# A change to a kernel

A Trainium2 kernel in raw Bass. Each change is traced through the code before it is run; then its result is given, and at the end why.

## The inputs

From the reference program:

~~~python
D_MODEL = 1024
BATCH = 1
SEQ = 256
DEPTH = 1
POOL_WINDOWS = (2, 4, 8, 16)
POOL_GROUPS = len(POOL_WINDOWS)
POOL_WIDTH = D_MODEL // 2
POOL_GROUP_DIM = POOL_WIDTH // POOL_GROUPS
ATTN_HEADS = 8
HEAD_DIM = 64
ATTN_WIDTH = ATTN_HEADS * HEAD_DIM
MOBA_BLOCK = 256
MOBA_TOPK = 3
MOBA_Q_CHUNK = 64
ROPE_THETA = 500000.0
ROT_DIM = HEAD_DIM // 4
N_BRANCHES = 2
IN_PROJ_WIDTH = POOL_WIDTH + 3 * ATTN_WIDTH + N_BRANCHES * D_MODEL
PEER_HEADS = 8
PEER_NKEYS = 128
PEER_EXPERTS = PEER_NKEYS * PEER_NKEYS
PEER_QDIM = 256
PEER_HALF = PEER_QDIM // 2
PEER_TOPK = 16
PEER_TOKEN_CHUNK = 128
EPS = 1e-6
NEG = -1e30
CHUNK = 64
N_HEADS_A = 8
N_HEADS_B = 8
D_A = N_HEADS_A * HEAD_DIM
D_B = N_HEADS_B * HEAD_DIM
D_MIX = D_A + D_B
N_LEFT_CHUNKS = 8
BAND_CHUNKS = N_LEFT_CHUNKS + 1
REL_CLIP = 128
Q_BLOCK = 128
D_FF = 2816
CONV_WIDTH = 3
LN_EPS = 1e-5
DEEPNORM_ALPHA = (2.0 * DEPTH) ** 0.25
DEEPNORM_BETA = (8.0 * DEPTH) ** -0.25
PROJ_COLS = 3 * D_A + N_HEADS_A + 3 * D_B
def setup_inputs(seed=0):
    out = dict(first_inputs(seed))
    for name, value in second_inputs(seed + 1).items():
        if name != "x":
            out[name + "_2"] = value
    return out
def setup_inputs(seed=0):
    import zlib
    import numpy as np
    out = dict(_drawn_inputs(seed))
    spreads = {}
    factors = {'b_ada': 4.549,
     'norm_mix_g': 8.0,
     'pool_scale': 3.049,
     'norm_ffn_g': 18.483,
     'norm_final_g': 2.731,
     'b_forget_2': 37.784,
     'rel_bias_2': 3.541,
     'ln1_b_2': 2.828,
     'conv_b_2': 6.493,
     'ln2_b_2': 2.839}
    for name, (base, spread) in spreads.items():
        noise = np.random.default_rng([zlib.crc32(name.encode()), seed]).standard_normal(out[name].shape)
        drawn = base * np.exp(spread * noise) if base else spread * noise
        out[name] = __import__('jax').numpy.asarray(drawn.astype(out[name].dtype))
    for name, factor in factors.items():
        out[name] = (out[name] * factor).astype(out[name].dtype)
    return out
~~~

## The kernel

This version passes the check below. Parts that the changes do not touch are left out, as marked.

~~~python
from collections import deque
from contextlib import ExitStack
import numpy as np
import concourse.bass as bass
from concourse import mybir
F32 = mybir.dt.float32
F32R = mybir.dt.float32r
U32 = mybir.dt.uint32
ALU = mybir.AluOpType
ACT = mybir.ActivationFunctionType
AX = mybir.AxisListType
P = 128
T = 256
D = 1024
KD = D // P
SLOT = 4096
NSLOT = 6
NW = 4
# ... lines 19 to 38 left out
def chunk_table():
    first = [("ada", 0, 0), ("ada", 2, 1), ("in", 0, 4), ("ada", 1, 2), ("ada", 3, 3), ("in", 1, 0), ("in", 2, 2),
             ("in", 3, 3), ("ada", 4, 1), ("ada", 6, 4), ("in", 4, 0), ("ada", 5, 1), ("in", 5, 2), ("ada", 7, 1),
             ("in", 6, 3), ("ada", 8, 1), ("br", 0, 0), ("ada", 9, 1), ("in", 7, 2), ("ada", 10, 1), ("br", 1, 3),
             ("ada", 11, 1), ("out", 0, 2), ("out", 1, 1), ("keys", 0, 0), ("q", 1, 6), ("q", 0, 3), ("q", 2, 7), ("q", 3, 4)]
# ... lines 44 to 46 left out
    quarters = {"ada": 0, "in": 4, "br": 4, "out": 4, "keys": 0, "q": 0, "in2": 4, "out2": 4, "up": 4, "down": 4}
    return [(kind, i, slot, 2 if (kind, i) == ("down", 5) else quarters[kind])
            for kind, i, slot in chunks], len(first)
CHUNKS, N_FIRST = chunk_table()
USED = ("ada", "in", "br", "out", "keys", "q", "in2", "out2", "up", "down")
QUARTERS = [(kind, i, slot, z) for kind, i, slot, nq in sorted(CHUNKS, key=lambda c: (USED.index(c[0]), c[1])) for z in range(nq)]
QUARTER = {(kind, i, z): q for q, (kind, i, _, z) in enumerate(QUARTERS)}
# ... lines 54 to 59 stand in the diff
ROUTE_STEPS = 16
STEPS_AHEAD = 22
# ... lines 62 to 69 stand in the diff
        had[b] = n
    return out
ROW_BUFS = row_buffers()
def batch_behind(n):
    return next(i for i, (b0, _) in enumerate(BATCHES) if b0 > n)
def query_plan():
# ... lines 76 to 78 left out
    for m in range(16 * (8 - EARLY_HEADS)):
        pieces.setdefault(row(m), []).append((EARLY_HEADS + m // 16, m % 16))
    for h in range(EARLY_HEADS, 8):
# ... lines 82 to 106 left out
class Mark:
    def __init__(self, sem, step=1):
        self.sem, self.step, self.n, self.at, self.settled = sem, step, 0, {}, False
    def put(self, name):
        self.n += self.step
        assert self.at.get(name, self.n) == self.n, name
        assert self.settled == (name in self.at), name
        self.at[name] = self.n
        return self.sem, self.step
    def of(self, name):
# ... lines 117 to 119 left out
class Engine:
    def __init__(self, e):
        self.e, self.passed = e, {}
    def wait_ge(self, mark, name):
        n = mark.of(name)
        if self.passed.get(mark.sem.name, 0) < n:
            self.passed[mark.sem.name] = n
            self.e.wait_ge(mark.sem, n)
# ... lines 128 to 130 left out
class Banks:
    def __init__(self, where):
        self.free, self.where = [(b, ()) for b in range(8)], where
    def take(self, pe, name):
        b, events = self.free.pop(0)
        self.where[name] = b
# ... lines 137 to 139 left out
    def give(self, name, mark, event, *more):
        self.free.append((self.where[name], ((mark, event), *more)))
def build(nc, x_in, c_in, consts, bands_in, bmask_in, cols, relb, rows, w_ada, w_in, w_pool, w_br, w_out, w_q, keysT, uv, w_in2, w_f2,
          w_out2, w_up, w_down, out):
    with ExitStack() as ctx:
        def sb(name, shape, dt=F32):
            return ctx.enter_context(nc.sbuf_tensor(name, shape, dt))
        def sem(name):
            return ctx.enter_context(nc.semaphore(name))
# ... lines 149 to 156 left out
        h_sb = sb("h_sb", [P, KD, T])
# ... lines 158 to 162 left out
        area = sb("area", [P, 6 * 1024])
# ... lines 164 to 166 left out
        prob = sb("prob", [P, 4, 384])
# ... lines 168 to 173 left out
        mod = sb("mod", [P, 48])
# ... lines 175 to 177 left out
        ps = [ctx.enter_context(nc.psum_tensor(f"ps{i}", [P, 512], F32)) for i in range(8)]
# ... lines 179 to 181 left out
        def C(name):
            a, b = COLS_AT[name]
            return cl[:, a:b]
# ... lines 185 to 188 left out
        slots = [ring[:, i * SLOT:(i + 1) * SLOT] for i in range(NW)] + [util[:, 0:SLOT], util[:, SLOT:2 * SLOT]]
# ... lines 190 to 193 left out
        def quarter(q):
# ... lines 195 to 212 left out
        A3 = area[:, :].rearrange("p (g j t) -> p g j t", g=6, j=4)
        qT, kT, yT, pT = A3[:, 1], A3[:, 2], A3[:, 4], A3[:, 5]
        ut = area[:, 0:1024].rearrange("p (s n) -> p s n", s=2)
        bands = h_sb[:, :, :].rearrange("p k t -> p (k t)")[:, 0:1536].rearrange("p (g n) -> p g n", g=4)
        vt = area[:, 3 * 1024:4 * 1024].rearrange("p (s n) -> p s n", s=2)
# ... lines 218 to 220 left out
        Q3 = area[:, 0:4096].rearrange("p (j t) -> p j t", j=16)
        s_all = util[:, 4096:8192].rearrange("p (z j n) -> p z j n", z=2, j=16)
        sidx = stat[:, 0:256].bitcast(U32)
        gw, av, wt = prob[:, 1:3, 0:128], prob[:, 1:3, 128:256], prob[:, 1:3, 256:384]
# ... lines 225 to 230 stand in the diff
        bmask = util[:, 3072:3456]
        qa, ka, qb, kb = A3[:, 0], A3[:, 1], A3[:, 2], A3[:, 3]
        va = area[:, 4096:5120].rearrange("p (s n) -> p s n", s=2)
        vb = area[:, 5120:6144].rearrange("p (s n) -> p s n", s=2)
        xt = x_sb[:, :, :].rearrange("p k t -> p (k t)").rearrange("p (s n) -> p s n", s=2)
        gate2, g_fin = (h_sb[:, :, :].rearrange("p k t -> p (k t)")[:, z * D:(z + 1) * D] for z in range(2))
        wf_hi, wf_lo = (small_r[:, 768 + 64 * z:832 + 64 * z].rearrange("p (k n) -> p k n", k=KD) for z in range(2))
        y_hi, y_lo = h_r, h2t_r
        ln1 = [area[:, z * D:(z + 1) * D] for z in range(2)]
        ln2 = [h2t[:, z, :] for z in range(2)]
        xg = {3: area[:, 2048:4096].rearrange("p (s n) -> p s n", s=2),
# ... lines 242 to 248 stand in the diff
        HALF = [slice(0, 512), slice(512, 1024)]
        by_rstd = [prob[:, 3, z * P:(z + 1) * P] for z in range(2)]
        def col(n, tt, what):
            c = 48 + 8 * tt + ("first", "sum", "squares", "part", "root", "rstd", "rstd alpha").index(what)
            return mx[:, c:c + 1]
# ... lines 254 to 256 left out
        vbuf = prob[:, :, :].rearrange("p a n -> p (a n)")[:, 0:1024].rearrange("p (a j t) -> p a j t", a=2, j=2)
        gbuf = probT[:, :, :].rearrange("p a n -> p (a n)")[:, 0:1024].rearrange("p (a j t) -> p a j t", a=2, j=2)
        cw, cb = C("cw"), C("cb")
        loaded = [Mark(sem(f"s_chunk{i}"), 16) for i in range(NW + 4)]
        half_loaded = {n: Mark(sem(f"s_half{n[0]}{n[1]}"), 16) for n in (("ada", 0), ("ada", 2), ("in", 0), ("ada", 1), ("ada", 3))}
        once = {n: Mark(sem("s_" + n), 16) for n in ("ct", "ct2", "cl", "x", "c", "bands", "wp", "wf", "rb", "bk", "gf", "g1", "b1", "g2", "b2")}
        arrived_in = {b: Mark(sem(f"s_rows{b[0]}{b[1]}"), 16) for b in bufs}
# ... lines 264 to 267 left out
        done = Mark(sem("s_pe"))
        acted = Mark(sem("s_act"))
        made = Mark(sem("s_dve"))
        marks = [*loaded, *half_loaded.values(), *once.values(), *arrived_in.values(), stored, high, low, done, acted, made]
        where = {}
# ... lines 273 to 307 left out
        beside_br = {5: (32, 33), 6: (34, 35), 7: (36, 37), 8: (38, 39), }
        beside1 = [("in", 4 + (u + 1) // 2, 2 * ((u + 1) % 2)) for u in range(7)]
        beside2 = [("in2", 3 + u // 2, 2 * (u % 2)) for u in range(6)]
        def sync(e):
            sp = Engine(e)
            def load(n):
                kind, i, slot, _ = CHUNKS[n]
                earlier = [c for c in CHUNKS[:n] if c[2] == slot]
                if N_FIRST <= n < N_FIRST + NW:
                    sp.wait_ge(done, ("rows", last_rows[slot]))
                elif (kind, i) == ("q", 1):
                    sp.wait_ge(done, ("quarter", 35))
                elif (kind, i) == ("q", 2):
                    sp.wait_ge(done, ("quarter", 39))
                elif (kind, i) == ("q", 3):
                    sp.wait_ge(made, ("merge", 3))
                elif earlier:
                    sp.wait_ge(*released(*earlier[-1][0:2]))
                src = keysT if kind == "keys" else sources[kind][i]
                e.dma_start(slots[slot][:, 0:src.shape[-1]], src).then_inc(*loaded[slot].put((kind, i)))
# ... lines 328 to 331 left out
            def load_half(kind, i, z):
                slot = SLOT_OF[kind, i]
                part = slice(2048 * z, 2048 * z + 2048)
                e.dma_start(slots[slot][:, part], sources[kind][i][:, part]).then_inc(
                    *(loaded[slot] if z else half_loaded[kind, i]).put((kind, i)))
            for kind, i in (("ada", 0), ("ada", 2)):
                load_half(kind, i, 0)
                load_half(kind, i, 1)
            load_half("in", 0, 0)
            for kind, i in (("ada", 1), ("ada", 3)):
# ... lines 342 to 352 stand in the diff
                    e.dma_start(bands, bands_in).then_inc(*once["bands"].put(0))
                load(n)
            sp.wait_ge(done, ("h2t", 1, 4))
            e.dma_start(g_fin[0:1, :], rows[0:1, :]).then_inc(*once["gf"].put(0))
            sp.wait_ge(arrived[255], 255)
            for n in range(N_FIRST, len(CHUNKS)):
                load(n)
# ... lines 360 to 362 left out
                if CHUNKS[n][0:2] == ("up", 1):
                    sp.wait_ge(done, ("heads", 2, 7))
                    for z, name in enumerate(("g1", "b1")):
                        e.dma_start(ln1[z], rows[1 + z:2 + z, :].broadcast_to([P, D])).then_inc(*once[name].put(0))
                if CHUNKS[n][0:2] == ("up", 4):
                    sp.wait_ge(done, ("mix2", 1, 1))
                    for z, name in enumerate(("g2", "b2")):
                        e.dma_start(ln2[z], rows[3 + z:4 + z, :].broadcast_to([P, D])).then_inc(*once[name].put(0))
            for tt in range(2):
                for half in range(2):
                    sp.wait_ge(made, ("row shift", 5, tt, half))
                    e.dma_start(out[tt * P:(tt + 1) * P, HALF[half]], xt[:, tt, HALF[half]]).then_inc(
                        *stored.put((tt, half)))
            sp.wait_ge(stored, (1, 1))
        def gpsimd(e):
            pool = Engine(e)
            for n in range(256):
                tt, k = divmod(n, 128)
                b, had = ROW_BUFS[n]
                pool.wait_ge(made, ("idx", tt, k // 16))
                if had is not None:
                    pool.wait_ge(done, ("rows", had))
# ... lines 385 to 392 stand in the diff
                                     in_offset=bass.IndirectOffsetOnAxis(ap=idx[:, tt, k:k + 1], axis=0)).then_inc(
                    *arrived[n].put(n))
        def scalar(e):
            act = Engine(e)
            def split_high(*qs):
                for q in qs:
                    kind, i, slot, _ = QUARTERS[q]
                    w, _, hi = quarter(q)
                    act.wait_ge(loaded[slot], (kind, i))
                    if Q2 <= q < Q2 + HI:
                        act.wait_ge(done, ("rows", last_rows[NW + q % HI // 4]))
                    elif q >= HI and QUARTERS[q - HI][0:2] != ("in", 0):
                        act.wait_ge(done, quarter_read(q - HI))
                    e.activation(hi, w, ACT.Copy).then_inc(*high.put(q))
# ... lines 407 to 409 left out
            def exps(att, i):
                p, m = prob[:, i % 4, :], mx[:, 8 * (i % 4):8 * (i % 4) + 8]
                for tt in range(2):
                    act.wait_ge(made, ("masked", att, i, tt))
                    e.activation(p[:, cols_of[tt]], p[:, cols_of[tt]], ACT.Exp, bias=m[:, tt:tt + 1], scale=-1.0,
                                 accum_out=m[:, 4 + tt:5 + tt]).then_inc(*acted.put(("exp", att, i, tt)))
# ... lines 416 to 421 left out
            def sqrt_table(where_to):
                e.activation(mx[:, where_to:where_to + 1], K("one"), ACT.Sqrt).then_inc(*acted.put(("root table", where_to)))
            def row_squares(n, tt):
                for half, what in enumerate(("part", "squares")):
                    act.wait_ge(made, ("rows added", n, tt, half))
                    e.activation(junk[3][:, HALF[half]], xt[:, tt, HALF[half]], ACT.Square, accum_out=col(n, tt, what)).then_inc(
                        *acted.put(("row squares", n, tt, half)))
            def row_root(n, tt):
                if n in (2, 3):
                    act.wait_ge(made, ("row part", n, tt))
                act.wait_ge(acted, ("row squares", n, tt, 1))
                act.wait_ge(once["ct"], 0)
                e.activation(col(n, tt, "root"), col(n, tt, "squares"), ACT.Sqrt,
                             bias=col(n, tt, "part") if n in (2, 3) else K("eps" if n == 1 else "eps5"), scale=1.0 / D).then_inc(*acted.put(("root", n, tt)))
            for half in range(2):
                act.wait_ge(done, ("c row", 1))
                e.activation(csig[:, HALF[half]], bank(("c row", half))[:, :], ACT.Sigmoid).then_inc(
# ... lines 439 to 441 left out
            for tt in range(2):
                act.wait_ge(once["x"], 0)
                e.activation(squared[tt], xt[:, tt, :], ACT.Square, accum_out=col(1, tt, "squares")).then_inc(
# ... lines 445 to 447 left out
            def modulated(k):
                act.wait_ge(done, ("turned rows", 1, k // 2))
                act.wait_ge(made, ("aff1", k // 4))
                e.activation(h_sb[:, k, :], pair(("turned rows", k // 2))[:, k % 2, :], ACT.Identity,
                             bias=mod[:, k:k + 1], scale=aff[:, k:k + 1]).then_inc(*acted.put(("modulated", k)))
            def modulated_high(k):
                act.wait_ge(acted, ("modulated", k))
                e.activation(hi_r[:, k, :], h_sb[:, k, :], ACT.Copy).then_inc(*acted.put(("x high", 1, k)))
            for k in range(4):
                modulated(k)
            for k in range(4):
# ... lines 459 to 468 stand in the diff
            split_high(10, 11)
            for z in (0, 2):
                copy_unit(unit("in", 1, z), qT[:, z:z + 2, :], -0.125)
                split_high(12 + z, 13 + z)
            copy_unit(unit("in", 2, 0), kT[:, 0:2, :])
            split_high(16, 17)
            copy_unit(unit("in", 2, 2), kT[:, 2:4, :])
            split_high(*range(18, 24))
# ... lines 477 to 479 left out
            act.wait_ge(made, ("ada", 6, 3))
            copy_unit(unit("in", 4, 0), gates[:, 0:2, :])
            split_high(24, 25)
            def gate_sigmoid(z):
                act.wait_ge(acted, unit("in", 5 + 2 * z, 2))
                e.activation(gates[:, 8 * z:8 * z + 8, :], gates[:, 8 * z:8 * z + 8, :], ACT.Sigmoid).then_inc(
                    *acted.put(("gate", z)))
# ... lines 487 to 490 left out
            for i in range(11):
# ... lines 492 to 502 left out
                if 1 <= i < 5:
# ... lines 504 to 506 left out
                    e.activation(pT[:, g, :], bank(("mix", g))[:, 0:T], ACT.Copy, scale=C("pscale")[:, g:g + 1]).then_inc(
                        *acted.put(("mix", g)))
                if i == 5:
                    for k in range(4):
# ... lines 511 to 519 stand in the diff
            xy_high(3)
            sqrt_table(44)
            for half in range(2):
                act.wait_ge(done, ("gate1", half))
                act.wait_ge(done, ("quarter", 35))
                e.activation(gate1[:, HALF[half]], bank(("gate1", half))[:, :], ACT.Copy).then_inc(
                    *acted.put(("gate1", half)))
            def shifted(tt, k):
                act.wait_ge(done, ("turned x1", tt, k // 4))
                act.wait_ge(made, "aff2")
                c = k % 4 * P
                e.activation(h_sb[:, k, tile[tt]], bank(("turned x1", tt, k // 4))[:, c:c + P], ACT.Identity,
# ... lines 532 to 537 stand in the diff
                e.activation(s_all[:, :, 2 * h:2 * h + 2, :],
                             bank(("scores", h))[:, :].rearrange("p (a j n) -> p a j n", a=2, j=2), ACT.Copy).then_inc(
                    *acted.put(("scores", h)))
            def tile_queries(h, tt):
                act.wait_ge(done, ("q", h, tt))
                e.activation(Q3[:, 2 * h:2 * h + 2, tile[tt]],
                             bank(("q", h, tt))[:, 0:T].rearrange("p (j n) -> p j n", j=2), ACT.Copy).then_inc(
                    *acted.put(("q", h, tt)))
# ... lines 546 to 554 left out
            def gate2_row(half):
                act.wait_ge(done, ("gate2", half))
                act.wait_ge(done, ("h2t", 1, 4))
                e.activation(gate2[:, HALF[half]], bank(("gate2", half))[:, :], ACT.Copy).then_inc(
                    *acted.put(("gate2", half)))
            def gain_row(half):
                act.wait_ge(done, ("gain", 1))
                e.activation(g_fin[:, HALF[half]], bank(("gain", half))[:, :], ACT.Copy).then_inc(
                    *acted.put(("gain", half)))
            def forget_high():
                act.wait_ge(once["wf"], 0)
                e.activation(wf_hi, wf[:, :].rearrange("p (k n) -> p k n", k=KD), ACT.Copy).then_inc(
                    *acted.put("wf high"))
            def gate_exp(tt, h0, nh):
                g3 = gw[:, tt, 16 * h0:16 * (h0 + nh)]
                act.wait_ge(made, ("gate diff", tt, h0))
                e.activation(g3, g3, ACT.Exp).then_inc(*acted.put(("gate exp", tt, h0)))
            row_squares(2, 0)
            row_root(2, 0)
            for k in range(4):
                shifted(0, k)
            tile_queries(0, 0)
            tile_scores(0, 0)
            turned_h2(0, 0)
            turned_h2(0, 4)
# ... lines 580 to 589 stand in the diff
                             bank(("turned x", n, tt, half))[:, :].rearrange("p (k t) -> p k t", k=4), ACT.Copy).then_inc(
                    *acted.put(("x high", n, tt, half)))
            for i, (b0, size) in enumerate(BATCHES):
# ... lines 593 to 606 left out
                for n in range(b0, b0 + size):
                    act.wait_ge(made, ("weight", b0))
                    if n >= 8:
                        act.wait_ge(done, ("rows", n - 8))
# ... lines 611 to 676 left out
            def centred_squares(n, tt):
# ... lines 678 to 680 left out
                e.activation(junk[4 + tt], xt[:, tt, :], ACT.Square, bias=col(n, tt, "sum"),
                             accum_out=col(n, tt, "squares")).then_inc(*acted.put(("row squares", n, tt, 1)))
# ... lines 683 to 695 left out
            def tap(i, z, dst):
                act.wait_ge(done, unit("up", i, z))
                for jj in range(2):
# ... lines 699 to 701 left out
                    e.activation(dst[:, jj, :], pair(unit("up", i, z))[:, jj, :], ACT.Identity, bias=cb[:, f:f + 1],
                                 scale=cw[:, 3 * f + 2:3 * f + 3]).then_inc(*acted.put(("tap", i, z, jj)))
# ... lines 704 to 728 left out
        def vector(e):
            dve = Engine(e)
            def split_low(*qs):
                for q in qs:
                    w, lo, hi = quarter(q)
                    dve.wait_ge(high, q)
                    e.tensor_tensor(lo, w, hi.bitcast(F32), ALU.subtract).then_inc(*low.put(q))
# ... lines 736 to 743 stand in the diff
                    e.tensor_tensor_reduce(wv, crow, wv, 1.0, 0.0, ALU.mult, ALU.add,
                                           mod[:, 4 * c + j:4 * c + j + 1]).then_inc(*made.put(("ada", c, j)))
            def x_low(n, src3, hi3, k, span=ALL):
# ... lines 747 to 749 left out
            def four_low(name, ks):
                src3, dst3, hi3 = (pT, A3r[:, 5], A3r[:, 0]) if name == "xp" else (yT, A3r[:, 4], A3r[:, 1])
                for k in ks:
                    dve.wait_ge(acted, (name + " high", k))
                    e.tensor_tensor(dst3[:, k, :], src3[:, k, :], hi3[:, k, :].bitcast(F32), ALU.subtract).then_inc(
                        *made.put((name + " low", k)))
            def rope(name):
                x3, scratch = rope_of[name]
                for j0 in (0, 2):
# ... lines 759 to 766 left out
                    e.tensor_tensor(xs, xs, ss, ALU.add).then_inc(*made.put(("roped", name, j0)))
# ... lines 768 to 787 left out
            def pool_gated(z):
                dve.wait_ge(done, ("quarter", 32 + z))
                dve.wait_ge(acted, ("gate", 0))
                dve.wait_ge(done, unit("in", 7, 2))
                e.tensor_tensor(merged[:, 2 * z:2 * z + 2, :], pair(("quarter", 32 + z)), gates[:, 2 * z:2 * z + 2, :],
                                ALU.mult).then_inc(*made.put(("gated", z)))
# ... lines 794 to 800 left out
            def rows_added(n, tt, halves=range(2)):
                gate, gated = gate1 if n == 2 else gate2, gated_of[n]
                for half in halves:
                    if n == 2:
                        dve.wait_ge(done, ("pv", 1, 7))
                        dve.wait_ge(done, ("mix1", tt, half))
                        dve.wait_ge(acted, ("gate1", 1))
                    else:
                        dve.wait_ge(done, ("acc", tt) if half == 0 else ("rows", 128 * tt + 127))
                        dve.wait_ge(acted, ("gate2", 1))
                    e.tensor_tensor(gated[:, HALF[half]], bank(("mix1" if n == 2 else "acc", tt, half))[:, :],
                                    gate[:, HALF[half]], ALU.mult).then_inc(*made.put(("gated rows", n, tt, half)))
                    dve.wait_ge(made, ("gated rows", n, tt, half))
                    e.tensor_tensor(xt[:, tt, HALF[half]], xt[:, tt, HALF[half]], gated[:, HALF[half]], ALU.add).then_inc(
                        *made.put(("rows added", n, tt, half)))
            def row_part(n, tt):
                dve.wait_ge(acted, ("row squares", n, tt, 0))
                e.tensor_scalar(col(n, tt, "part"), col(n, tt, "part"), 1.0 / D, K("eps"), ALU.mult, ALU.add).then_inc(
                    *made.put(("row part", n, tt)))
            def row_rstd(n, tt):
                dve.wait_ge(acted, ("root", n, tt))
                e.reciprocal(col(n, tt, "rstd"), col(n, tt, "root")).then_inc(*made.put(("row rstd", n, tt)))
            def row_diagonal(n, tt):
                row_rstd(n, tt)
                dve.wait_ge(made, ("row rstd", n, tt))
                if n == 2:
                    dve.wait_ge(done, ("turn", 1, 7))
                if n == 4:
                    dve.wait_ge(done, ("turn", 2, 15))
                e.tensor_scalar(by_rstd[tt], ident, col(n, tt, "rstd"), None, ALU.mult).then_inc(
                    *made.put(("row diagonal", n, tt)))
                if n > 2:
                    e.tensor_scalar(col(n, tt, "rstd alpha"), col(n, tt, "rstd"), ALPHA, None, ALU.mult).then_inc(
                        *made.put(("row rstd alpha", n, tt)))
            for half in range(2):
                dve.wait_ge(acted, ("csig", half))
                e.tensor_tensor(crow[:, HALF[half]], csig[:, HALF[half]], bank(("c row", half))[:, :], ALU.mult).then_inc(
# ... lines 838 to 840 left out
            def affine1(kh):
# ... lines 842 to 844 left out
                dve.wait_ge(made, ("ada", 2 + kh, 3))
                e.tensor_tensor(both, both, C("b_ada")[:, 0:16].rearrange("p (a k) -> p a k", a=2)[:, :, four],
                                ALU.add).then_inc(*made.put(("mod1", kh)))
                dve.wait_ge(made, ("mod1", kh))
                e.scalar_tensor_tensor(aff[:, four], mod[:, 8 + 4 * kh:12 + 4 * kh], 1.0, C("g_mix")[:, four], ALU.add,
                                       ALU.mult).then_inc(*made.put(("aff1", kh)))
            ada(0)
            ada(2)
            affine1(0)
            ada(1)
            ada(3)
# ... lines 856 to 865 stand in the diff
            split_low(14, 15)
            ada(6)
            split_low(16, 17)
            ada(5)
            split_low(18, 19)
            rope("k")
            split_low(20, 21)
            ada(7)
            split_low(*range(22, 26))
            for i in range(11):
# ... lines 876 to 878 left out
                    normed(1, i - 1)
                split_low(*beside_in.get(i, ()))
                if i == 10:
# ... lines 882 to 898 stand in the diff
            pool_gated(3)
            for z in range(4):
                m, g = merged[:, 2 * z:2 * z + 2, :], gates[:, 8 + 2 * z:10 + 2 * z, :]
                dve.wait_ge(done, ("quarter", 36 + z))
                dve.wait_ge(acted, ("gate", 1))
                e.tensor_tensor(g, pair(("quarter", 36 + z)), g, ALU.mult).then_inc(*made.put(("gated", 4 + z)))
                dve.wait_ge(made, ("gated", 4 + z))
                e.tensor_tensor(m, m, g, ALU.add).then_inc(*made.put(("merge", z)))
            def shifted(tt):
                for k in range(4, KD):
                    dve.wait_ge(done, ("turned x1", tt, 1))
                    e.tensor_scalar(h_sb[:, k, tile[tt]], bank(("turned x1", tt, 1))[:, (k - 4) * P:(k - 3) * P],
                                    aff[:, 8 + k:9 + k], mod[:, 24 + k:25 + k], ALU.mult, ALU.add).then_inc(
                        *made.put(("shifted", tt, k)))
# ... lines 913 to 919 stand in the diff
            cv = small[:, 272:336].rearrange("p (j n) -> p j n", j=4)
            hi = small[:, 336:400].rearrange("p (j n) -> p j n", j=4)
            lo = small[:, 400:464].rearrange("p (j n) -> p j n", j=4)
            ex = [prob[:, 0, 64 * z:64 * z + 64].rearrange("p (j n) -> p j n", j=4) for z in range(2)]
# ... lines 924 to 948 left out
            def route(tt, h0, nh, mem):
# ... lines 950 to 958 left out
                for h in range(nh):
                    e.tensor_tensor(cand[:, h, :].rearrange("p (a c) -> p a c", a=16),
                                    sv4[:, h, 0, :].unsqueeze(2).broadcast_to([P, 16, 16]),
                                    sv4[:, h, 1, :].unsqueeze(1).broadcast_to([P, 16, 16]), ALU.add).then_inc(
# ... lines 963 to 973 left out
                dve.wait_ge(made, (*key, "col"))
                e.tensor_copy(lo[:, 0:nh, :], ci[:, 0:nh, :]).then_inc(*made.put((*key, "lo")))
                for z, pos in ((0, hi), (1, lo)):
# ... lines 977 to 985 left out
                    e.tensor_reduce(ex[z][:, 0:nh, :], hot[:, 0:nh], AX.X, ALU.add).then_inc(
                        *made.put((*key, "picked", z)))
                dve.wait_ge(made, (*key, "picked", 1))
                e.scalar_tensor_tensor(ex[0][:, 0:nh, :], ex[0][:, 0:nh, :], 128.0, ex[1][:, 0:nh, :], ALU.mult,
                                       ALU.add).then_inc(*made.put((*key, "expert")))
# ... lines 991 to 999 left out
                e.tensor_reduce(mx[:, 32:32 + nh], g3, AX.X, ALU.add).then_inc(*made.put((*key, "total")))
# ... lines 1001 to 1005 left out
                yield
            def advance(steps, n):
# ... lines 1008 to 1022 stand in the diff
                e.tensor_tensor(xg[3][:, tt, HALF[half]], xt[:, tt, HALF[half]], g_fin[:, HALF[half]], ALU.mult).then_inc(
                    *made.put(("row gain", 3, tt, half)))
            def x3_again(tt):
                dve.wait_ge(made, ("row rstd alpha", 3, tt))
                e.tensor_scalar(xt[:, tt, :], xg[3][:, tt, :], col(3, tt, "rstd alpha"), None, ALU.mult).then_inc(
# ... lines 1028 to 1076 left out
            e.tensor_scalar(fz, bank("forget")[0:8, 0:T], C("bf")[0:8, :], None, ALU.add).then_inc(*made.put("fz"))
# ... lines 1078 to 1082 left out
            e.tensor_tensor_scan(cum, ones[0:8, 0:1].broadcast_to([8, T]), fl, 0.0, ALU.mult, ALU.add).then_inc(
# ... lines 1084 to 1112 left out
            def row_mean(n, tt, name, *ready):
                for event in ready:
                    dve.wait_ge(*event)
                for half in range(2):
# ... lines 1117 to 1119 left out
                    e.tensor_tensor_reduce(xt[:, tt, HALF[half]], xt[:, tt, HALF[half]], bank((name, tt, half))[:, :], 1.0,
                                           col(n, tt, "first") if half else 0.0, ALU.add, ALU.add,
                                           col(n, tt, "sum" if half else "first")).then_inc(
                        *made.put(("row sum", n, tt, half)))
                dve.wait_ge(made, ("row sum", n, tt, 1))
                e.tensor_scalar(col(n, tt, "sum"), col(n, tt, "sum"), -1.0 / D, None, ALU.mult).then_inc(
                    *made.put(("row mean", n, tt)))
            def row_centre(n, tt, g):
                dve.wait_ge(made, ("row mean", n, tt))
                e.scalar_tensor_tensor(xg[n][:, tt, :], xt[:, tt, :], col(n, tt, "sum"), g, ALU.add, ALU.mult).then_inc(
                    *made.put(("row gain", n, tt)))
            def x4_again(tt):
                dve.wait_ge(made, ("row rstd alpha", 4, tt))
                dve.wait_ge(made, "b1 alpha")
                e.scalar_tensor_tensor(xt[:, tt, :], xg[4][:, tt, :], col(4, tt, "rstd alpha"), ln1[1], ALU.mult,
                                       ALU.add).then_inc(*made.put(("x4", tt)))
            def row_shift(tt):
                row_rstd(5, tt)
                dve.wait_ge(made, ("row rstd", 5, tt))
                for half in range(2):
                    e.scalar_tensor_tensor(xt[:, tt, HALF[half]], xg[5][:, tt, HALF[half]], col(5, tt, "rstd"),
                                           ln2[1][:, HALF[half]], ALU.mult, ALU.add).then_inc(
# ... lines 1142 to 1162 left out
            def conv(i, z, dst):
                v = pair(unit("up", i, z))
                for m in (1, 0):
                    sh = 2 - m
                    for jj in range(2):
                        f = 2 * i + jj + (KF if z else 0)
                        dve.wait_ge(acted, ("tap", i, z, 1))
                        if m == 0:
                            dve.wait_ge(made, ("conv1", i, z, jj))
                        e.scalar_tensor_tensor(dst[:, jj, sh:T], v[:, jj, 0:T - sh], cw[:, 3 * f + m:3 * f + m + 1],
                                               dst[:, jj, sh:T], ALU.mult, ALU.add).then_inc(
# ... lines 1174 to 1202 left out
        def tensor(e):
            pe = Engine(e)
            banks = Banks(where)
            def group(name):
                return ps[banks.take(pe, name)]
# ... lines 1208 to 1212 left out
            def columns(kind, i, z, x, x_ready, freed, emptied=None):
                name = unit(kind, i, z)
                o = group(name)
                for jj in range(2):
# ... lines 1217 to 1224 left out
                    ins.then_inc(*done.put(("quarter", q)))
                banks.give(name, freed, emptied or name)
            def tokens(kind, i, z, x, x_ready):
# ... lines 1228 to 1236 left out
                for tt in range(2):
# ... lines 1238 to 1244 left out
                    if tt == 0 and z == 0:
                        ins.then_inc(*done.put(("quarter", q)))
                    elif z == 0:
                        ins.then_inc(*done.put(("quarter", q + 1)))
# ... lines 1249 to 1292 left out
            def turned_rows(tt):
                pe.wait_ge(made, ("row diagonal", 1, tt))
                for j in range(4):
# ... lines 1296 to 1300 left out
                    ins.then_inc(*done.put(("turned rows", tt, j)))
# ... lines 1302 to 1312 left out
            def spread(name, row, half):
                o = group((name, half))
                e.matmul(o[:, :], ones[0:1, :], row[0:1, HALF[half]], start=True, stop=True).then_inc(
# ... lines 1316 to 1326 left out
            for k0 in (0, 4):
                pe.wait_ge(loaded[SLOT_OF["in", 0]] if k0 else half_loaded["in", 0], ("in", 0))
# ... lines 1329 to 1350 left out
            def branch(br, z, ks=range(4)):
# ... lines 1352 to 1363 left out
                if ks[-1] == 3:
                    ins.then_inc(*done.put(("quarter", q)))
# ... lines 1366 to 1393 left out
            for half in range(2):
                o = group(("gate1", half))
                pe.wait_ge(made, "mod2")
                for k in range(4):
                    c = 16 + 4 * half + k
                    ins = e.matmul(o[:, k * P:(k + 1) * P], mod[:, c:c + 1].broadcast_to([P, P]), ident, start=True,
                                   stop=True)
                ins.then_inc(*done.put(("gate1", half)))
                banks.give(("gate1", half), acted, ("gate1", half))
            for ks in (range(3), range(3, 4)):
                for z in range(2):
# ... lines 1405 to 1419 stand in the diff
                pe.wait_ge(loaded[SLOT_OF["q", c]], ("q", c))
                for m in pieces:
                    if m == 0:
                        group(("q", h))
                    jj, k = divmod(m, KD)
                    z = 2 * (h % 2) + jj
                    for tt in range(2):
                        pe.wait_ge(made if k >= 4 else acted, ("shifted", tt, k))
                    ins = e.matmul(bank(("q", h))[:, jj * T:(jj + 1) * T], w[:, k, z * P:(z + 1) * P], h_sb[:, k, :],
                                   start=(k == 0), stop=(k == KD - 1))
                    if m == 15:
                        ins.then_inc(*done.put(("q", h)))
                        banks.give(("q", h), acted, ("q", h))
            def tile_queries(h, tt):
                w = slots[SLOT_OF["q", 0]].rearrange("p (k n) -> p k n", k=KD)
                o = group(("q", h, tt))
                pe.wait_ge(loaded[SLOT_OF["q", 0]], ("q", 0))
                for k in range(KD):
                    pe.wait_ge(made if k >= 4 else acted, ("shifted", tt, k))
                    for jj in range(2):
                        z = 2 * h + jj
                        ins = e.matmul(o[:, jj * P:(jj + 1) * P], w[:, k, z * P:(z + 1) * P], h_sb[:, k, tile[tt]],
# ... lines 1442 to 1447 stand in the diff
                pe.wait_ge(acted, ("q", h, tt))
                for z in range(2):
# ... lines 1450 to 1452 left out
                banks.give(("scores", h, tt), acted, ("scores", h, tt))
            def scores(h):
                o = group(("scores", h))
# ... lines 1456 to 1462 left out
                banks.give(("scores", h), acted, ("scores", h))
            def turned_h2(tt, k0):
                o = group(("h2t", tt, k0))
                pe.wait_ge(made, ("shifted", tt, 7))
                pe.wait_ge(acted, ("shifted", tt, 3))
                for k in range(4):
                    ins = e.transpose(o[:, k * P:(k + 1) * P], h_sb[:, k0 + k, tile[tt]], ident)
                ins.then_inc(*done.put(("h2t", tt, k0)))
# ... lines 1471 to 1477 stand in the diff
                                   stop=True)
                ins.then_inc(*done.put(("gate2", half)))
                banks.give(("gate2", half), acted, ("gate2", half))
            def gain_row(half):
                pe.wait_ge(once["gf"], 0)
                spread("gain", g_fin, half)
# ... lines 1484 to 1501 stand in the diff
                    o = group(("turned x", 4, tt, half))
                    for k in range(4):
# ... lines 1504 to 1520 left out
            for n in range(256):
# ... lines 1522 to 1533 left out
                ins.then_inc(*done.put(("rows", n)))
# ... lines 1535 to 1649 left out
            for k in range(KF - 6):
                down(k, 0, (0, 1))
                down(k, 1, (0, 1)).then_inc(*done.put(("quarter", QUARTER["down", k // 4, k % 4])))
# ... lines 1653 to 1679 left out
    def put(name, v):
        a, b = CONST_AT[name]
        c[:, a:b] = v
# ... lines 1683 to 1776 left out
~~~

## The check

Each version is built for the chip and then run in the instruction-level simulator with its race detector on. The run must end, and the outputs must be finite and agree with the reference within bounds. A version can fail by a data race, a semaphore race, a deadlock, NaN or inf, wrong values, a read of memory that it has not written, or a refusal by the build. The simulator fills memory that was never written with NaN and refuses most reads of bytes that still belong to an earlier tile.

## Change 1, to the kernel above

~~~diff
--- before.py
+++ after.py
@@ -54,6 +54,7 @@
 SLOT_OF = {(kind, i): slot for kind, i, slot, _ in CHUNKS}
 Q2 = QUARTER["in2", 0, 0]
 FIRST_BUFS = ((0, 1), (2, 0), (2, 1), (1, 0), (1, 1), (3, 0), (3, 1))
+QUERIES_BUF = (NSLOT, 0)
 LATER_BUFS = {26: ((4, 0), 3), 27: ((4, 1), 3), 58: ((5, 0), 5), 59: ((5, 1), 5), 93: ((0, 0), 7)}
 BATCHES = [(n, 2) for n in range(0, 96, 2)] + [(n, 4) for n in range(96, 248, 4)] + [(n, 1) for n in range(248, 256)]
 ROUTES = [(0, h, 1) for h in range(8)] + [(1, h, 2) for h in (0, 2, 4, 6)]
@@ -62,8 +63,8 @@
 EARLY_HEADS = 2
 TOKEN_CHUNKS = (("in", 0), ("in", 3), ("in2", 2), ("in2", 5))
 def row_buffers():
-    queue, had, out = deque(FIRST_BUFS), {}, []
-    for n in range(256):
+    queue, had, out = deque(FIRST_BUFS), {}, [(QUERIES_BUF, None)]
+    for n in range(1, 256):
         b = LATER_BUFS[n][0] if n in LATER_BUFS else queue.popleft()
         out.append((b, had.get(b)))
         queue.append(b)
@@ -225,6 +226,7 @@
         keys3 = slots[SLOT_OF["keys", 0]][:, 0:2048].rearrange("p (j n) -> p j n", j=16)
         diag = probT[:, :, :].rearrange("p a n -> p (a n)")[:, 0:1024].rearrange("p (a n) -> p a n", a=8)
         bufs = {(s, z): ring[:, (2 * s + z) * 2048:(2 * s + z + 1) * 2048] for s in range(NSLOT) for z in range(2)}
+        bufs[QUERIES_BUF] = area[:, 1024:3072]
         row_buf = [bufs[b] for b, _ in ROW_BUFS]
         last_rows = {s: max(n for n, (b, _) in enumerate(ROW_BUFS) if b[0] == s) for s in range(NSLOT)}
         bm = util[:, 0:3072].rearrange("p (h n) -> p h n", h=8)
@@ -242,7 +244,7 @@
               4: area[:, 2048:4096].rearrange("p (s n) -> p s n", s=2),
               5: util[:, 6144:8192].rearrange("p (s n) -> p s n", s=2)}
         gated_of = {2: probT[:, :, :].rearrange("p a n -> p (a n)")[:, 0:D], 3: area[:, 0:D]}
-        junk = {3: area[:, D:2 * D], 4: prob[:, :, :].rearrange("p a n -> p (a n)")[:, 0:D],
+        junk = {3: area[:, 3 * D:4 * D], 4: prob[:, :, :].rearrange("p a n -> p (a n)")[:, 0:D],
                 5: probT[:, :, :].rearrange("p a n -> p (a n)")[:, 0:D]}
         gate1 = area[:, 5 * D:6 * D]
         squared = [area[:, 4 * D:5 * D], area[:, 5 * D:6 * D]]
@@ -342,11 +344,12 @@
                 load_half(kind, i, 0)
                 load_half(kind, i, 1)
             load_half("in", 0, 1)
+            load(5)
             e.dma_start(ct[:, CONST_FIRST:], consts[:, CONST_FIRST:]).then_inc(*once["ct2"].put(0))
             e.dma_start(wf[:, :], w_f2).then_inc(*once["wf"].put(0))
             sp.wait_ge(made, ("crow", 1))
             e.dma_start(wp, w_pool).then_inc(*once["wp"].put(0))
-            for n in range(5, N_FIRST):
+            for n in range(6, N_FIRST):
                 if CHUNKS[n][0:2] == ("ada", 6):
                     sp.wait_ge(made, ("x low", 1, 7))
                     sp.wait_ge(done, ("tokens", 0, 1))
@@ -385,8 +388,10 @@
                 elif n in LATER_BUFS:
                     h = LATER_BUFS[n][1]
                     pool.wait_ge(done, ("scores", 7) if h == 7 else ("q", h))
+                elif b == QUERIES_BUF:
+                    pool.wait_ge(done, ("quarter", 39))
                 elif b[0] == SLOT_OF["q", 0]:
-                    pool.wait_ge(done, ("q", 1, 1))
+                    pool.wait_ge(done, ("q", 1, 1) if b[1] else "half of q")
                 else:
                     pool.wait_ge(done, {0: ("quarter", 35), 2: ("mix1", 1, 0), 1: ("mix1", 1, 1)}[b[0]])
                 e.indirect_dma_start(out=row_buf[n], out_offset=None, in_=uv,
@@ -459,10 +464,9 @@
                 modulated_high(k)
             for k in range(4, 8):
                 modulated(k)
-            split_high(4, 5)
             for k in range(4, 8):
                 modulated_high(k)
-            split_high(*range(6, 10))
+            split_high(*range(4, 10))
             for tt in range(2):
                 act.wait_ge(done, ("tokens", 0, tt))
                 e.activation(ut[:, tt, :], bank(("tokens", 0, tt))[:, :], ACT.Copy).then_inc(*acted.put(("u", tt)))
@@ -511,9 +515,9 @@
                         act.wait_ge(acted, ("mix", k))
                         act.wait_ge(done, ("mix", 3))
                         e.activation(A3r[:, 0, k, :], pT[:, k, :], ACT.Copy).then_inc(*acted.put(("xp high", k)))
+                if i in (7, 9):
+                    gate_sigmoid((i - 7) // 2)
                 split_high(*beside_br.get(i, ()))
-                if i in (8, 9):
-                    gate_sigmoid(i - 8)
                 if i == 9:
                     for k in range(3):
                         xy_high(k)
@@ -532,6 +536,7 @@
                              bias=mod[:, 24 + k:25 + k], scale=aff[:, 8 + k:9 + k]).then_inc(
                     *acted.put(("shifted", tt, k)))
             def queries(h):
+                act.wait_ge(done, ("rows", 0))
                 copy_unit(("q", h), Q3[:, 2 * h:2 * h + 2, :])
             def scores(h):
                 act.wait_ge(done, ("scores", h))
@@ -580,10 +585,10 @@
             row_squares(2, 1)
             row_root(2, 1)
             tile_queries(1, 0)
+            gate_exp(*ROUTES[0])
             for k in range(4):
                 shifted(1, k)
             tile_scores(1, 0)
-            gate_exp(*ROUTES[0])
             def turned_high(n, dst3, tt, half):
                 act.wait_ge(done, ("turned x", n, tt, half))
                 e.activation(dst3[:, 4 * half:4 * half + 4, tile[tt]],
@@ -736,8 +741,8 @@
             def copy_unit(name, dst):
                 dve.wait_ge(done, name)
                 e.tensor_copy(dst, pair(name)).then_inc(*made.put(name))
-            def ada(c):
-                for j in range(4):
+            def ada(c, js=range(4)):
+                for j in js:
                     dve.wait_ge(half_loaded["ada", c] if c < 4 and j < 2 else loaded[SLOT_OF["ada", c]], ("ada", c))
                     wv = slots[SLOT_OF["ada", c]][:, j * D:(j + 1) * D]
                     dve.wait_ge(made, ("crow", 1))
@@ -856,10 +861,9 @@
             affine1(1)
             for k in range(4):
                 x_low(1, h_sb, hi_r, k)
-            split_low(4, 5)
             for k in range(4, 8):
                 x_low(1, h_sb, hi_r, k)
-            split_low(*range(6, 12))
+            split_low(*range(4, 12))
             ada(4)
             split_low(12, 13)
             rope("q")
@@ -882,17 +886,22 @@
                     four_low("xy", range(3))
                 if i >= 4 and i % 2 == 0:
                     attended(1, i - 3)
-                if i in (0, 2, 4, 6):
+                if i == 6:
+                    four_low("xp", range(4))
+                if i in (0, 2, 4):
                     ada(8 + i // 2)
+                if i in (7, 8):
+                    ada(11, range(2 * (i - 7), 2 * (i - 7) + 2))
+                split_low(*beside_br.get(i, ()))
                 if i == 7:
-                    dve.wait_ge(made, ("ada", 11, 3))
-                    e.tensor_tensor(mod[:, 16:48], mod[:, 16:48], C("b_ada")[:, 16:48], ALU.add).then_inc(*made.put("mod2"))
+                    dve.wait_ge(made, ("ada", 10, 3))
+                    e.tensor_tensor(mod[:, 16:40], mod[:, 16:40], C("b_ada")[:, 16:40], ALU.add).then_inc(*made.put("mod2"))
                     dve.wait_ge(made, "mod2")
                     e.scalar_tensor_tensor(aff[:, 8:16], mod[:, 32:40], 1.0, C("g_ffn"), ALU.add, ALU.mult).then_inc(
                         *made.put("aff2"))
-                if i == 6:
-                    four_low("xp", range(4))
-                split_low(*beside_br.get(i, ()))
+                if i == 9:
+                    dve.wait_ge(made, ("ada", 11, 3))
+                    e.tensor_tensor(mod[:, 40:48], mod[:, 40:48], C("b_ada")[:, 40:48], ALU.add).then_inc(*made.put("mod gate2"))
                 if i >= 8:
                     pool_gated(i - 8)
             four_low("xy", (3,))
@@ -913,7 +922,6 @@
             rows_added(2, 0)
             row_part(2, 0)
             row_diagonal(2, 0)
-            rows_added(2, 1, (0,))
             shifted(0)
             sv = small[:, 16:144].rearrange("p (j n) -> p j n", j=8)
             sif = small[:, 144:272].rearrange("p (j n) -> p j n", j=8)
@@ -1008,15 +1016,14 @@
                 for _ in range(n):
                     next(steps, None)
             routing = (step for group in ROUTES for step in route(*group, area[:, 4096:6144]))
-            advance(routing, 8)
-            rows_added(2, 1, (1,))
-            advance(routing, 2)
+            advance(routing, 14)
+            rows_added(2, 1)
+            advance(routing, 1)
             row_part(2, 1)
+            row_diagonal(2, 1)
             advance(routing, 1)
-            row_diagonal(2, 1)
-            advance(routing, 3)
             shifted(1)
-            advance(routing, STEPS_AHEAD - 14)
+            advance(routing, STEPS_AHEAD - 16)
             def row_gain(tt, half):
                 dve.wait_ge(made, ("rows added", 3, tt, half))
                 dve.wait_ge(acted, ("gain", half))
@@ -1405,15 +1412,18 @@
                     branch(1, z, ks)
             for z in (2, 3):
                 branch(1, z)
-            def mixed(tt, half):
-                o = group(("mix1", tt, half))
+            def mixed(tt, half, ks=range(KD)):
+                if ks[0] == 0:
+                    group(("mix1", tt, half))
+                o = ps[where["mix1", tt, half]]
                 w = slots[SLOT_OF["out", half]].rearrange("p (k n) -> p k n", k=KD)
                 pe.wait_ge(loaded[SLOT_OF["out", half]], ("out", half))
-                for k in range(KD):
+                for k in ks:
                     pe.wait_ge(made, ("merge", k // 2))
                     ins = e.matmul(o[:, :], merged[:, k, tile[tt]], w[:, k, :], start=(k == 0), stop=(k == KD - 1))
-                ins.then_inc(*done.put(("mix1", tt, half)))
-                banks.give(("mix1", tt, half), made, ("gated rows", 2, tt, half))
+                if ks[-1] == KD - 1:
+                    ins.then_inc(*done.put(("mix1", tt, half)))
+                    banks.give(("mix1", tt, half), made, ("gated rows", 2, tt, half))
             def queries(h, pieces):
                 c = h // 2
                 w = slots[SLOT_OF["q", c]].rearrange("p (k n) -> p k n", k=KD)
@@ -1442,6 +1452,22 @@
                                        start=(k == 0 and jj == 0), stop=(k == KD - 1 and jj == 1))
                 ins.then_inc(*done.put(("q", h, tt)))
                 banks.give(("q", h, tt), acted, ("q", h, tt))
+            def second_tile_queries():
+                w = slots[SLOT_OF["q", 0]].rearrange("p (k n) -> p k n", k=KD)
+                o = [group(("q", h, 1)) for h in range(EARLY_HEADS)]
+                for k in range(KD):
+                    pe.wait_ge(made if k >= 4 else acted, ("shifted", 1, k))
+                    for h in range(EARLY_HEADS):
+                        for jj in range(2):
+                            z = 2 * h + jj
+                            ins = e.matmul(o[h][:, jj * P:(jj + 1) * P], w[:, k, z * P:(z + 1) * P], h_sb[:, k, tile[1]],
+                                           start=(k == 0 and jj == 0), stop=(k == KD - 1 and jj == 1))
+                        if k == KD - 1:
+                            ins.then_inc(*done.put(("q", h, 1)))
+                    if k == 3:
+                        ins.then_inc(*done.put("half of q"))
+                for h in range(EARLY_HEADS):
+                    banks.give(("q", h, 1), acted, ("q", h, 1))
             def tile_scores(h, tt):
                 o = group(("scores", h, tt))
                 pe.wait_ge(loaded[SLOT_OF["keys", 0]], ("keys", 0))
@@ -1471,7 +1497,7 @@
                 banks.give(("h2t", tt, k0), acted, ("h2t", tt, k0))
             def gate2_row(half):
                 o = group(("gate2", half))
-                pe.wait_ge(made, "mod2")
+                pe.wait_ge(made, "mod gate2")
                 for k in range(4):
                     c = 40 + 4 * half + k
                     ins = e.matmul(o[:, k * P:(k + 1) * P], mod[:, c:c + 1].broadcast_to([P, P]), ident, start=True,
@@ -1484,18 +1510,18 @@
                 banks.give(("gain", half), acted, ("gain", half))
             mixed(0, 0)
             mixed(0, 1)
-            mixed(1, 0)
+            mixed(1, 0, range(4))
             turned_x1(0)
             tile_queries(0, 0)
             turned_h2(0, 0)
             turned_h2(0, 4)
             tile_scores(0, 0)
+            mixed(1, 0, range(4, KD))
             mixed(1, 1)
             tile_queries(1, 0)
             turned_x1(1)
             tile_scores(1, 0)
-            for h in range(EARLY_HEADS):
-                tile_queries(h, 1)
+            second_tile_queries()
             def shift_x(tt):
                 pe.wait_ge(once["b1"], 0)
                 for half in range(2):
~~~

### Trace

1. Hunks in order.
- QUERIES_BUF (6,0) is added. Row 0 uses it, and rows 1 to 255 rotate through FIRST_BUFS and LATER_BUFS.
- It is mapped to area[1024:3072].
- junk[3] moves from area[1024:2048] to area[3072:4096].
- SP loads chunk 5 before ct2, wf and wp.
- Pool row 0 waits quarter 39, and buffer (3,0) waits "half of q".
- ACT: split_high(4,5) comes later, gate_sigmoid runs at i 7 and 9, queries(h) waits rows 0, and gate_exp is earlier.
- DVE: ada takes js; split_low(4,5) comes later; ada 11 runs at i 7 and 8; mod2 covers 16:40; "mod gate2" covers 40:48; rows_added(2,1) and the routing are reordered.
- PE: mixed(1,0) is split, second_tile_queries is added, and gate2_row waits "mod gate2".

2. Row rotation. n=0 is (6,0) with had None; n=1 is (0,1), n=2 is (2,0), n=7 is (3,1), and n=8 is (0,1) with had 1. At n=26 (4,0) enters. (6,0) is never appended, so it serves once. arrived_in iterates `for b in bufs`, and bufs holds the new key, so a semaphore exists. `last_rows` covers slots 0 to 5 and is recomputed. Consistent.

3. Who else uses area[1024:3072] while row 0 lies there? qT and kT, and the "xy" high part in A3r[:, 1]; the branch matmuls end at `pool.wait_ge(done, ("quarter", 39))`. Q3 columns for head h are 512h to 512h+512, so heads 0 and 1 end at 1024 and heads 2 to 5 fall inside. ACT's `act.wait_ge(done, ("rows", 0))` guards those writes. Whether ACT issues queries(2) ahead of row 0's weights is in left-out lines; pieces are laid beside rows, which gives no sign of a cycle.

4. "half of q". Buffer (3,0) is slot 3 columns 0:2048, which are k 0 to 3 of w. second_tile_queries increments at k=3 after both heads' matmuls; matmuls complete in program order, and tile_queries for tile 0 precede. Columns 2048:4096 keep waiting for ("q",1,1), put after k=7. The two heads hold separate banks, and each start=True comes once per bank. Closed by `if k == 3`.

5. ada 11 and mod. ada 10 fills mod 40:44 and ada 11 fills 44:48. mod2 adds 16:40 after ada 10,3; it reads no ada 11 column. The later add on 40:48 waits ada 11,3, issued at i=8 with js 2,3. gate1 reads 16:24, shifted reads 24:32 and aff2 reads 32:40, all under mod2. gate2_row reads 40:48 under the new name. No column is added twice.

6. load(5) is ("in",1) in slot 0, whose earlier user is ada 0, so SP blocks until ada 0 releases it. ada 0 needs crow and its own loads, already issued. ct2 now comes after; whether anything before ada(0) on DVE needs ct2 is in omitted lines 838 to 840. The printed parts do not need it.

7. ACT and DVE splits of quarters 4 and 5. ACT issues x high 4 to 7 and then quarter 4; DVE takes x_low 4 to 7 and then split_low(4). Same order on both sides, no cycle. gate_sigmoid(0) at i=7 waits on an ACT copy of in 5; beside1 puts that at u=2, well before.

8. mixed(1,0) keeps its bank open over turned_x1(0) to tile_scores(0,0). Those use other banks, since give comes only after k=7, so no start clears its written bits. DVE's half 0 of rows_added(2,1) now follows 14 routing steps, which need only tile 0's head 0 scores, and these precede on PE. gate_exp on ACT comes after row_root(2,1), which needs row_part, after step 15. If step 15 waited for the exponential there would be a cycle; the reduction's wait is left out. With 16 steps per route, the final piece at step 16 follows row_diagonal, which suits the order.

9. Routing memory is area[4096:6144], and gate1 is area[5120:6144], i.e. mem[1024:2048]. Previously half 0 was read before any routing step and half 1 after 8. Now both are read after 14 steps of a one-head route. One head's cand takes 256 columns and hot at least 256, but the offsets inside mem are omitted (950 to 958). This remains an open risk of wrong values.

10. junk[3] at its new place. For n=2: vt is in 3072:4096, but rows_added(2) waits `("pv", 1, 7)` and ACT waits rows added. Heads 6 and 7 of Q3 are written much later. That use is safe.

11. For n=3, row_squares writes `junk[3][:, HALF[half]]` whatever n is; row_part and row_root cover n 3 as well, so this helper serves it. The same region has another owner: `xg = {3: area[:, 2048:4096]` with s=2, so xg[3][:, 1] is 3072:4096, exactly junk[3]. The old 1024:2048 was outside it.

12. Trace tt=1, half 0. DVE puts ("rows added",3,1,0). ACT waits for that and writes the squares to area[3072:3584]. DVE's row_gain(1,0) waits `made ("rows added", 3, tt, half)` and `acted ("gain", half)`, then writes xg[3][:, 1, 0:512], the same area[3072:3584]. Neither printed wait mentions row squares. Half 1 repeats this on 3584:4096. The engines run independently, so nothing in these helpers orders the two writes.

13. Could the call order save it? If DVE issued row_diagonal(3,1) first, its wait for ("root",3,1) would imply both squares had completed. The calls are in omitted lines 1028 to 1076. But row_gain is split by half and waits only for its own half, the form of work placed while ACT squares. x3_again waits on the rstd separately, which also fits gain first. Squares landing last would also put x squared where the gained x is wanted.

14. Weighing. Buffer 6, the half-of-q release and the mod split are ordered by their printed waits. Open risks are gate1 under the routing scratch and the omitted step boundaries. The strongest fault is junk[3] over xg[3] tile 1, two engines writing the same columns after one common event. The forecast is a data race there, with wrong values second; a pass requires an unseen order of calls.

Verdict before the run: it fails with a data race (chance of passing: 30 in 100).

### Result

The version failed with a data race.

~~~text
RaceCondition: Single-core race (core 0)
WRITE(area) without proper synchronization with prior op WRITE(area) which is Activation instruction #532, but this WRITE is only synchronized with Activation instructions through #530.
Prior Instruction I-2250 : ACT Activation wait:S[s_dve]>=997 out=[dt.float32@area_set+3072:[[6144, 128], [1, 512]], dt.float32@mx_set+59:[[64, 128], [1, 1]]] in=[dt.float32@x_sb_set+1024:[[2048, 128], [1, 512]], 0, 1, 0] func=ActivationFunctionType.Square  update:S[s_act]++1
Current Instruction I-4562 : DVE TensorTensor out=[dt.float32@area_set+3072:[[6144, 128], [1, 512]]] in=[dt.float32@x_sb_set+1024:[[2048, 128], [1, 512]], dt.float32@h_sb_set+1024:[[2048, 128], [1, 512]]] op=AluOpType.mult  update:S[s_dve]++1
~~~

## Trying a fix

Steps 11 and 12 found this. mx+59 is `col(3, 1, "part")`, so #532 is `row_squares(3, 1)` half 0; I-4562 is `row_gain(1, 0)` into `xg[3]`. Only the n=2 squares need area[3072:4096], because row 0 fills area[1024:3072]; n=3 can keep the old columns.

~~~diff
--- before.py
+++ after.py
@@ -245,5 +245,5 @@
               5: util[:, 6144:8192].rearrange("p (s n) -> p s n", s=2)}
         gated_of = {2: probT[:, :, :].rearrange("p a n -> p (a n)")[:, 0:D], 3: area[:, 0:D]}
-        junk = {3: area[:, 3 * D:4 * D], 4: prob[:, :, :].rearrange("p a n -> p (a n)")[:, 0:D],
+        junk = {2: area[:, 3 * D:4 * D], 3: area[:, D:2 * D], 4: prob[:, :, :].rearrange("p a n -> p (a n)")[:, 0:D],
                 5: probT[:, :, :].rearrange("p a n -> p (a n)")[:, 0:D]}
         gate1 = area[:, 5 * D:6 * D]
@@ -430,5 +430,5 @@
                 for half, what in enumerate(("part", "squares")):
                     act.wait_ge(made, ("rows added", n, tt, half))
-                    e.activation(junk[3][:, HALF[half]], xt[:, tt, HALF[half]], ACT.Square, accum_out=col(n, tt, what)).then_inc(
+                    e.activation(junk[n][:, HALF[half]], xt[:, tt, HALF[half]], ACT.Square, accum_out=col(n, tt, what)).then_inc(
                         *acted.put(("row squares", n, tt, half)))
             def row_root(n, tt):
~~~

The n=3 squares return to area[1024:2048], outside `xg[3]` and `gated_of[3]`, as in the passing version; row 0 has long been read by then. The n=2 squares stay in area[3072:4096], clear of row 0's buffer, and the run got past them. No wait or space is added. The remaining risk is a fault hidden behind this one, chiefly wrong values if the routing scratch covers `gate1` before `rows_added(2, 1)` reads it. A pass is more likely. Chance of passing: 82 in 100.

The patched version passed the check.

The pass confirms that separate scratch columns remove the race, and that none of the risks in the forecast shows in the check; the patched version was not run on a chip. The patch cures the fault and gives up neither overlap nor any part of the change that row 0's buffer needs. A wait in `row_gain` for `("row squares", 3, 1, half)`, at tile 1 alone, would also order the writes, but would hold DVE behind the squares.

## Why change 1 failed

The rule that decides the case is that two writes to the same bytes from different engines need a wait that covers the first write. The Trainium skill's big-picture page says that engines run in parallel and that unsynchronised access to the same memory is a real hazard. Before the change the same waits sufficed, because the squares had columns that the gained x never used. On a chip, squares landing last would replace the gained x that `x3_again` reads; not run.

The trace in hindsight. The forecast was right. Steps 11 and 12 decided it: the overlap of the scratch with `xg[3][:, 1]`, then the two waits of `row_gain` that leave out the squares.

Step 13 rested on a guess about the calls in left-out lines; the message settles that no earlier wait covered the Square. Step 3's order of `queries(2)`, step 6's `ct2`, step 8's possible cycle and step 9's `gate1` under the routing scratch also rested on left-out lines. The patched version keeps all of these and passed, so none is a fault that the check sees.

To carry over. When a scratch region shared by several calls is moved to suit one of them, list every call that writes it and compare the new columns with the buffers live at each call. Where they overlap, check that the other engine's waits cover the scratch write itself, not only the event that released both.
